# A change to a kernel

A Trainium2 kernel in Tile for eight cores. Each change is traced through the code before it is run; then its result is given, and at the end why.

## The inputs

From the reference program:

~~~python
D_MODEL = 1024
BATCH = 1
SEQ = 256
DEPTH = 1
GRID_W = 64
RET_HEADS = 4
RET_DK = 64
RET_DV = 64
NAT_HEADS = 4
NAT_DIM = 64
NAT_KH = 8
NAT_KW = 16
HGRN_HEADS = 4
HGRN_DK = 64
HGRN_DV = 64
DIFF_HEADS = 4
DIFF_DQK = 64
DIFF_DV = 128
N_BRANCH = 4
CHUNK = 64
Q_BLOCK = 128
N_EXPERTS = 64
TOP_K = 8
N_GROUPS = 8
TOPK_GROUPS = 4
EXPERT_HIDDEN = 256
SHARED_HIDDEN = 256
ROUTED_SCALE = 2.5
MOE_BLOCK = 128
EPS = 1e-5
MASK_VALUE = -1e30
ALPHA = (2.0 * DEPTH) ** 0.25
BETA = (8.0 * DEPTH) ** -0.25
RET_QK = RET_HEADS * RET_DK
RET_V = RET_HEADS * RET_DV
NAT_W = NAT_HEADS * NAT_DIM
HGRN_K = HGRN_HEADS * HGRN_DK
HGRN_V = HGRN_HEADS * HGRN_DV
DIFF_QK = DIFF_HEADS * 2 * DIFF_DQK
DIFF_V = DIFF_HEADS * DIFF_DV
SPLITS = (RET_QK, RET_QK, RET_V, RET_V,
          NAT_W, NAT_W, NAT_W,
          HGRN_K, HGRN_K, HGRN_K, HGRN_V, HGRN_V,
          DIFF_QK, DIFF_QK, DIFF_V)
IN_WIDTH = sum(SPLITS)
kernel_name = 'hybrid_gated_encoder_block'
def setup_float32(seed: int = 0) -> dict:
    key = jax.random.key(0)
    ks = iter(jax.random.split(key, 32))
    nrm = lambda shape, scale: scale * jax.random.normal(next(ks), shape, jnp.float32)
    L, D = DEPTH, D_MODEL
    return {
        'x': nrm((BATCH, SEQ, D), 1.0),
        'ln_in_g': 1.0 + nrm((D,), 0.02),
        'ln_in_b': nrm((D,), 0.02),
        'w_in': nrm((L, D, IN_WIDTH), D ** -0.5),
        'w_gate': nrm((L, D, N_BRANCH * D), D ** -0.5),
        'b_gate': nrm((L, N_BRANCH * D), 0.1),
        'w_br_ret': nrm((L, RET_V, D), RET_V ** -0.5),
        'w_br_nat': nrm((L, NAT_W, D), NAT_W ** -0.5),
        'w_br_hgrn': nrm((L, HGRN_V, D), HGRN_V ** -0.5),
        'w_br_diff': nrm((L, DIFF_V, D), DIFF_V ** -0.5),
        'w_out': nrm((L, D, D), BETA * D ** -0.5),
        'ret_gn': 1.0 + nrm((L, RET_HEADS, RET_DV), 0.02),
        'nat_rpb': nrm((L, NAT_HEADS, 2 * NAT_KH - 1, 2 * NAT_KW - 1), 0.1),
        'hgrn_lb': nrm((L, 2, HGRN_K), 1.0),
        'hgrn_gn': 1.0 + nrm((L, HGRN_HEADS, HGRN_DV), 0.02),
        'diff_lambda': nrm((L, 4, DIFF_DQK), 0.1),
        'diff_subln': 1.0 + nrm((L, DIFF_HEADS, DIFF_DV), 0.02),
        'ln1_g': 1.0 + nrm((L, D), 0.02),
        'ln1_b': nrm((L, D), 0.02),
        'w_router': nrm((L, D, N_EXPERTS), D ** -0.5),
        'router_bias': nrm((L, N_EXPERTS), 0.01),
        'w_e_gate': nrm((L, N_EXPERTS, D, EXPERT_HIDDEN), D ** -0.5),
        'w_e_up': nrm((L, N_EXPERTS, D, EXPERT_HIDDEN), D ** -0.5),
        'w_e_down': nrm((L, N_EXPERTS, EXPERT_HIDDEN, D), BETA * EXPERT_HIDDEN ** -0.5),
        'w_s_gate': nrm((L, D, SHARED_HIDDEN), D ** -0.5),
        'w_s_up': nrm((L, D, SHARED_HIDDEN), D ** -0.5),
        'w_s_down': nrm((L, SHARED_HIDDEN, D), BETA * SHARED_HIDDEN ** -0.5),
        'ln2_g': 1.0 + nrm((L, D), 0.02),
        'ln2_b': nrm((L, D), 0.02),
    }
def setup_float32(seed=0):
    import zlib
    import numpy as np
    out = dict(_drawn_inputs(seed))
    spreads = {}
    factors = {'ret_gn': 3.95,
     'nat_rpb': 3.574,
     'hgrn_gn': 4.619,
     'diff_subln': 3.894,
     'ln2_g': 3.112,
     'ln2_b': 2.739}
    for name, (base, spread) in spreads.items():
        noise = np.random.default_rng([zlib.crc32(name.encode()), seed]).standard_normal(out[name].shape)
        drawn = base * np.exp(spread * noise) if base else spread * noise
        out[name] = jnp.asarray(drawn.astype(out[name].dtype))
    for name, factor in factors.items():
        out[name] = (out[name] * factor).astype(out[name].dtype)
    return out
def setup_inputs():
    return {k: jnp.asarray(v).astype(jnp.bfloat16) for k, v in setup_float32(0).items()}
~~~

## The kernel

This version passes the check below. Parts that the changes do not touch are left out, as marked.

~~~python
import math
from contextlib import ExitStack
import concourse.bass as bass
from concourse import mybir
BF = mybir.dt.bfloat16
F32 = mybir.dt.float32
F16 = mybir.dt.float16
I32 = mybir.dt.int32
U16 = mybir.dt.uint16
AF = mybir.ActivationFunctionType
OP = mybir.AluOpType
AXX = mybir.AxisListType.X
G8 = [list(range(8))]
AX = ("core_a", "core_b", "hbm")
EPS = 1e-5
ALPHA = 2.0 ** 0.25
SL = 64
NB = 256 // SL - 1
NL = 6
SLOTS = [(0, 1024, 64), (256, 1280, 64), (2048, 3072, 128), (2304, 3136, 128), (768, 3584, 128),
         (2816, 3648, 128), (512, 1536, 64), (2560, 4096, 128), (1792, 4160, 128)]
def input_shard_spec():
    e = (None, AX, None, None)
    return {
        "w_e_gate": e, "w_e_up": e, "w_e_down": e,
        "w_br_ret": (None, None, AX), "w_br_nat": (None, None, AX),
        "w_br_hgrn": (None, None, AX), "w_br_diff": (None, None, AX),
        "w_out": (None, AX, None),
        "w_s_gate": (None, None, AX), "w_s_up": (None, None, AX), "w_s_down": (None, AX, None),
    }
def kernel(tc, ins, outs):
    with ExitStack() as st:
        _body(st, tc, ins, outs)
def _body(st, tc, ins, outs):
    nc = tc.nc
    V, A, PE, PL, SP = nc.vector, nc.scalar, nc.tensor, nc.gpsimd, nc.sync
    cp = st.enter_context(tc.sbuf_pool(name="cp", bufs=1))
    wk = st.enter_context(tc.sbuf_pool(name="wk", bufs=2))
    ps = st.enter_context(tc.psum_pool(name="ps", bufs=8))
    def T(shape, dt, name, tag=None):
        return cp.tile(shape, dt, name=name, tag=tag or name)
    def PS(name, dt=F32):
        return ps.tile([128, 512 if dt == F32 else 1024], dt, name=name, tag="ps")
# ... lines 44 to 48 left out
    ii = T([128, 64], I32, "ii")
    PL.iota(jj[:], [[0, 64]], base=0, channel_multiplier=1)
    PL.iota(ii[:].rearrange("p (a b) -> p a b", a=2), [[0, 2], [1, 32]], base=0, channel_multiplier=0)
    cji = T([128, 64], I32, "cji")
    PL.iota(cji[:], [[1, 64]], base=0, channel_multiplier=0)
    id16 = T([128, 128], F16, "id16")
    idb = T([128, 128], BF, "idb")
    warm = T([128, 256], F16, "warm")
    for i, v in enumerate((id16, idb)):
        V.memset(v[:], 0.0)
        tc.keep_in_program_order(PL.affine_select(out=v[:], in_=v[:], pattern=[[1, 128]], compare_op=OP.not_equal, fill=1.0, base=0, channel_multiplier=-1))
    V.memset(warm[:], 0.0)
    pin = tc.keep_in_program_order
    x_sb = T([128, 2, 1024], BF, "x_sb", "pm")
    for t in range(2):
        SP.dma_start(out=x_sb[:, t, :], in_=ins["x"][0, t * 128:(t + 1) * 128, :])
    rows = T([64, 128], BF, "rows")
    V.memset(rows[32:64, :], 0.0)
    A.dma_start(out=rows[0:8, :], in_=ins["ln_in_g"][:].rearrange("(k p) -> k p", p=128))
    A.dma_start(out=rows[8:16, :], in_=ins["ln_in_b"][:].rearrange("(k p) -> k p", p=128))
    xo = T([128, 256], BF, "xo")
    for t in range(2):
        A.dma_start(out=xo[t * 64:(t + 1) * 64, :], in_=ins["x"][0, bass.ds(pid * 16 + t * 128, 16), :].rearrange("pp (q j) -> q pp j", q=4))
    wall = T([128, 8, 6144], BF, "wall")
    weg = lambda e: wall[:, e, 0:2048].rearrange("p (k n) -> p k n", k=8)
    weu = lambda e: wall[:, e, 2048:4096].rearrange("p (k n) -> p k n", k=8)
    wed = lambda e: wall[:, e, 4096:6144].rearrange("p (k n) -> p k n", k=2)
    chain = []
    def bulk(out, in_, depth=4):
        d = SP.dma_start(out=out, in_=in_)
        if len(chain) >= depth:
            tc.add_manual_dep(d.ins, chain[-depth].ins.name,
                              mybir.DependencyInfo(mybir.DependencyClass.Sync, mybir.DependencyReason.DATA),
                              reason="limit the transfers in flight")
        chain.append(d)
    wq = wall[:, 7, 0:4608].rearrange("p (k s n) -> p k s n", k=8, s=9)
    for i in (2, 3, 8, 4, 5, 0, 1, 6, 7):
        a, b, m = SLOTS[i]
        off = h * 64 + a + isb * (b - a)
        if m == 128:
            off = off + isb * h * 64
        bulk(wq[:, :, i, :], ins["w_in"][0, :, bass.ds(off, 64)].rearrange("(k p) n -> p k n", p=128))
        if len(chain) == 4:
            SP.dma_start(out=rows[16:48, :], in_=ins["b_gate"][0].rearrange("(k p) -> k p", p=128))
# ... lines 93 to 114 left out
    def load_expert(e):
        for hf in range(2):
            ks = slice(hf * 4, hf * 4 + 4)
            bulk(weg(e)[:, ks, :], ins["w_e_gate"][0, e].rearrange("(k p) n -> p k n", p=128)[:, ks, :])
            bulk(weu(e)[:, ks, :], ins["w_e_up"][0, e].rearrange("(k p) n -> p k n", p=128)[:, ks, :])
        for hf in range(2):
            bulk(wed(e)[:, hf, :], ins["w_e_down"][0, e].rearrange("(k p) n -> p k n", p=128)[:, hf, :])
# ... lines 122 to 126 left out
    V.memset(nidb[:], 0.0)
    PL.affine_select(out=nidb[:], in_=nidb[:], pattern=[[1, 128]], compare_op=OP.not_equal, fill=-1.0, base=0, channel_multiplier=-1)
    antf = T([128, 128], F16, "antf")
    V.memset(antf[:], 0.0)
    PL.affine_select(out=antf[:], in_=antf[:], pattern=[[1, 128]], compare_op=OP.not_equal, fill=1.0, base=-127, channel_multiplier=1)
    anti = T([128, 128], BF, "anti")
    V.memset(anti[:], 0.0)
    for hb in range(2):
        PL.affine_select(out=anti[:], in_=anti[:], pattern=[[1, 128]], compare_op=OP.not_equal, fill=1.0, base=-63 - 128 * hb, channel_multiplier=1)
    ln8 = T([128, 1], F32, "ln8")
    V.memset(ln8[:], -math.log(8.0))
    hc4 = T([128, 4, 3], F32, "hc4")
    for i in range(4):
        lf, lb = math.log1p(-(2.0 ** (-5 - 2 * i))), math.log1p(-(2.0 ** (-6 - 2 * i)))
        V.memset(hc4[:, i, 0:1], (lf - lb) / 2)
        V.memset(hc4[:, i, 1:2], -(lf + lb) / 2)
        V.memset(hc4[:, i, 2:3], -8.0 * 2.0 ** (-2.0 * (i + 1)))
    hc = T([128, 3], F32, "hc")
    V.tensor_copy(hc[:].unsqueeze(1), hc4[:, bass.ds(h, 1), :])
    scr = wall[:, 5, :].bitcast(F32)
    dist = scr[:, 0:512].bitcast(I32)
    PL.iota(dist.rearrange("p (a b) -> p a b", a=2), [[-128, 2], [1, 256]], base=0, channel_multiplier=-1)
    bsi = T([128, 129], I32, "bsi")
    PL.iota(bsi[:, 0:128].rearrange("p (a b c) -> p a b c", a=2, b=4), [[64, 2], [0, 4], [1, 16]], base=0, channel_multiplier=0)
    PL.iota(bsi[:, 128:129], [[0, 1]], base=0, channel_multiplier=1)
    one16 = T([128, 128], F16, "one16")
    V.memset(one16[:], 1.0)
    tri = T([128, 128], F16, "tri")
    PL.affine_select(out=tri[:], in_=one16[:], pattern=[[1, 128]], compare_op=OP.is_gt, fill=0.0, base=0, channel_multiplier=-1)
    ioi = T([128, NB + 1, SL], I32, "ioi")
    PL.iota(ioi[:].rearrange("p a s -> p (a s)"), [[1, (NB + 1) * SL]], base=-1000, channel_multiplier=0)
    rpb = T([128, 2, 4, 64], BF, "rpb")
    for r in range(4):
        src = ins["nat_rpb"][0, bass.ds(h, 1), :, :]
        src = src.rearrange("o a b -> o (a b)")
        a0 = (7 - r) * 31 + 15 - 63
        src = _reap(src[:, a0:a0 + 64], [[1, 64], [31, 4], [1, 64]])
        PL.dma_start(out=rpb[64 * (r % 2):64 * (r % 2) + 64, r // 2, :, :], in_=src)
    dd = scr[:, 1024:1536]
    db = T([128, 512], BF, "db")
    PL.tensor_copy(dd, dist)
    A.activation(db[:], dd, AF.Abs, scale=hc[:, 2:3])
    ad = scr[:, 512:1024]
    dm = wall[:, 6, 4096:5120].bitcast(F32)
    A.activation(ad, dd, AF.Abs, scale=hc[:, 1:2])
    nb8 = T([128, 8, 64], BF, "nb8")
    PL.memset(nb8[:], -8e30)
    lamb = T([128, 256], BF, "lamb")
    PL.dma_start(out=lamb[:], in_=ins["diff_lambda"][0].rearrange("a b -> (a b)").unsqueeze(0).to_broadcast([128, 256]))
    vecs = T([128, 6, 256], BF, "vecs")
    for i, n in enumerate(["ln_in_g", "ln_in_b", "ln1_g", "ln1_b", "ln2_g", "ln2_b"]):
        src = ins[n][:] if n.startswith("ln_in") else ins[n][0]
        for t in range(2):
            PL.dma_start(out=vecs[t * 64:(t + 1) * 64, i, :], in_=_reap(src, [[256, 4], [0, 16], [1, 256]]))
    rbb = T([128, 64], BF, "rbb")
    PL.dma_start(out=rbb[:], in_=ins["router_bias"][0:1, :].to_broadcast([128, 64]))
    PL.tensor_scalar(dm, dd, hc[:, 0:1], None, op0=OP.mult)
    PL.tensor_tensor(dm, dm, ad, op=OP.subtract)
    wps = [PS("w0")]
    V.memset(wps[0][:, 0:1], 0.0)
    def keep_warm(n, rhs=None):
        w = wps[0]
        rhs = warm[:] if rhs is None else rhs
        for i in range(n):
            tc.keep_in_program_order(PE.matmul(w[:, 0:256], lhsT=warm[:, 0:128], rhs=rhs, start=True, stop=True))
    thr = T([128, NL - 1], F32, "thr")
    for lv in range(1, NL):
        V.memset(thr[:, lv - 1:lv], float(2 ** (lv - 1)))
    jl = T([128, 64], I32, "jl")
    V.tensor_scalar(jl[:], jj[:], 31, None, op0=OP.bitwise_and)
# ... lines 197 to 208 left out
    for t in range(2):
# ... lines 210 to 213 left out
        A.activation(rstd[:, t:t + 1], lnv[:, t:t + 1], AF.Exp, scale=-0.5)
        V.tensor_scalar(xn[:, t, :], x_sb[:, t, :], mv[:, t, 0:1], rstd[:, t:t + 1], op0=OP.subtract, op1=OP.mult)
    cols = T([128, 64], F32, "cols")
    hT = T([128, 8, 256], F16, "hT", "hT")
    where = {0: (0, 0), 1: (0, 1), 2: (0, 2), 3: (0, 3), 4: (2, 0), 5: (1, 0), 6: (1, 1), 7: (1, 2)}
    KO = (0, 5, 1, 2, 6, 3, 7, 4)
    hcol = T([128, 6], F32, "hcol")
    def head_col(i):
        colp2 = PS("colp2", BF)
        PE.transpose(colp2[:, 0:64], rows[:], idb[0:64, 0:64])
        V.tensor_copy(cols[:, 16:64], colp2[:, 16:64])
        if i == 0:
            V.tensor_scalar(hcol[:, 0:1], cols[:, bass.ds(h + 48, 1)], 0.8, None, op0=OP.mult)
        else:
            V.tensor_copy(hcol[:, 1:2], cols[:, bass.ds(h + 52, 1)])
        for b in range(4):
            PL.tensor_scalar(hcol[:, 2 + b:3 + b], cols[:, bass.ds(pid + (16 + b * 8), 1)], -1.0, None, op0=OP.mult)
    ybuf = T([128, 2, 256], F16, "ybuf")
    PL.memset(ybuf[:], 0.0)
    gate = T([128, 4, 256], F16, "gate")
    gps = [PS("gp0"), PS("gp1")]
    for g in gps:
        V.memset(g[:, 0:1], 0.0)
    def gate_mm(b, ks):
        for k in ks:
            tc.keep_in_program_order(PE.matmul(gps[b // 2][:, (b % 2) * 256:(b % 2 + 1) * 256], lhsT=wgt[:, k, b, :], rhs=hT[:, k, :],
                                               start=(k == 0), stop=(k == 7)))
    def gates(half):
        hb = slice(half * 2, half * 2 + 2)
        lg = scr[:, 2048:3072].rearrange("p (b n) -> p b n", b=4)
        for b in (half * 2, half * 2 + 1):
            A.activation(lg[:, b, :], gps[half][:, (b % 2) * 256:(b % 2 + 1) * 256], AF.Exp, bias=hcol[:, 2 + b:3 + b], scale=-1.0)
        A.activation(lg[:, hb, :], lg[:, hb, :], AF.Ln, bias=1.0)
        return A.activation(gate[:, hb, :], lg[:, hb, :], AF.Exp, scale=-1.0)
    def rms_tail(oall, g_col, out, mult, v):
        osq = wk.tile([128, 256], BF, name="osq", bufs=1)
        A.activation(osq[:], oall, AF.Square)
        msp = PS("msp")
        PE.matmul(msp[:, 0:256], lhsT=onesq[:, v, :], rhs=osq[:], start=True, stop=True)
        rs = wk.tile([128, 256], F32, name="rs", bufs=1)
        if mult is not None:
            tt = wk.tile([128, 256], F32, name="tt", tag="sg2", bufs=1)
            V.scalar_tensor_tensor(tt[:], oall, g_col, mult, op0=OP.mult, op1=OP.mult)
        A.activation(rs[:], msp[:, 0:256], AF.Ln, bias=epst[:])
        A.activation(rs[:], rs[:], AF.Exp, scale=-0.5)
        if mult is None:
            V.scalar_tensor_tensor(out, oall, g_col, rs[:], op0=OP.mult, op1=OP.mult)
        else:
            V.tensor_tensor(out, tt[:], rs[:], op=OP.mult)
    def proj(out, s, n, rhs_of_k):
        for k in KO:
            pin(PE.matmul(out, lhsT=wq[:, k, s:s + n, :].rearrange("p s n -> p (s n)"), rhs=rhs_of_k(k), start=(k == KO[0]), stop=(k == KO[-1])))
    bsel = T([128, 128], F32, "bsel")
    def own_stats(z, after=None):
        s6 = wk.tile([128, 6], F32, name="s6")
        bn = V.bn_stats(s6[:], z)
        if after is not None:
            tc.add_manual_dep(bn.ins, after.ins.name, mybir.DependencyInfo(mybir.DependencyClass.Sync, mybir.DependencyReason.DATA),
                              reason="not ahead of the arms")
        m2 = wk.tile([128, 2], F32, name="m2")
        V.bn_aggr(m2[:], s6[:])
        V.scalar_tensor_tensor(m2[:, 1:2], m2[:, 0:1], m2[:, 0:1], m2[:, 1:2], op0=OP.mult, op1=OP.add)
        return m2
    def own_norm(z, m2, g, b, outs_, warm=0):
        sp = PS("stp")
        tc.keep_in_program_order(PE.matmul(sp[:, 0:2], lhsT=bsel[:], rhs=m2[:], start=True, stop=True))
        keep_warm(warm)
        rs1 = wk.tile([128, 1], F32, name="rs1")
        pin(V.tensor_scalar(rs1[:], sp[:, 0:1], sp[:, 0:1], sp[:, 1:2], op0=OP.mult, op1=OP.subtract))
        zn = wk.tile([128, 256], F32, name="zn", tag="PQ6", bufs=1)
        A.activation(rs1[:], rs1[:], AF.Ln, bias=epst[:], scale=-1.0)
        pin(V.scalar_tensor_tensor(zn[:], z, sp[:, 0:1], g, op0=OP.subtract, op1=OP.mult))
        A.activation(rs1[:], rs1[:], AF.Exp, scale=-0.5)
        for o in outs_:
            V.scalar_tensor_tensor(o, zn[:], rs1[:], b, op0=OP.mult, op1=OP.add)
        return zn, rs1
    def split16(v, hl):
        V.tensor_copy(hl[0][:], v[:])
        V.tensor_tensor(hl[1][:], v[:], hl[0][:], op=OP.subtract)
    ah = T([128, 256], F32, "ah")
    ahl = [T([128, 256], F16, "ah_hi"), T([128, 256], F16, "ah_lo")]
    def own_in():
        b0 = V.tensor_scalar(bsi[:, 128:129], bsi[:, 128:129], 79, None, op0=OP.bitwise_and)
        bsf = T([128, 129], F32, "bsf")
        V.tensor_copy(bsf[:], bsi[:])
        V.tensor_scalar(bsel[:], bsf[:, 0:128], bsf[:, 128:129], 0.25, op0=OP.is_equal, op1=OP.mult)
        tc.add_manual_dep(b0.ins, after.ins.name, mybir.DependencyInfo(mybir.DependencyClass.Sync, mybir.DependencyReason.DATA),
                          reason="not ahead of the arms")
        return own_stats(xo[:], after)
    def own_in2():
        own_norm(xo[:], own_m2, vecs[:, 0, :], vecs[:, 1, :], [ah[:]], warm=18)
        V.tensor_scalar(ah[:], ah[:], ALPHA, None, op0=OP.mult)
        split16(ah, ahl)
    S32 = T([128, 2, 2, 32], F16, "S32")
    S128 = T([128, 2, 2, 128], F16, "S128")
    SX = T([128, 2, 128], F16, "SX")
    PL.memset(S32[:], 0.0)
    PL.memset(S128[:], 0.0)
    fwd = lambda k: hT[:, k, :]
    rev = lambda k: hT[:, k, ::-1]
    qk = T([64, 2, 256], F16, "qk")
    vt = T([128, 2, 192], F16, "vt")
    def front(n):
        keep_warm(n)
        colp = PS("colp", BF)
        PE.transpose(colp[:, 0:16], rows[0:16, :], idb[0:16, 0:16])
        V.tensor_copy(cols[:, 0:16], colp[:, 0:16])
        tps = [PS("tpv", F16), PS("tpa", F16), PS("tpw", F16)]
        for t in range(2):
            for k in KO:
                i, c = where[k]
                c0 = c * 256 + t * 128
                PE.transpose(tps[i][:, c0:c0 + 128], xn[:, t, k * 128:(k + 1) * 128], id16[:])
            keep_warm(6 if t == 0 else 4)
        for k in KO:
            i, c = where[k]
            i = tps[i][:, c * 256:c * 256 + 256]
            if k < 5:
                pin(V.tensor_scalar(hT[:, k, :], i, cols[:, k:k + 1], cols[:, 8 + k:9 + k], op0=OP.mult, op1=OP.add))
            else:
                pin(A.activation(hT[:, k, :], i, AF.Identity, bias=cols[:, 8 + k:9 + k], scale=cols[:, k:k + 1]))
        qp0 = PS("qp0")
        proj(qp0[:, 0:256], 2, 2, fwd)
        return qp0
    with tc.If(pid < 4) as arm:
        qp = [front(14)]
        gt = wk.tile([128, 64], F32, name="gt", bufs=1)
        pin(V.tensor_tensor(gt[:], ii[:], jl[:], op=OP.is_gt))
        xf = wk.tile([128, 64], F32, name="xf", bufs=1)
        V.tensor_copy(xf[:], xr[:])
        V.tensor_tensor(xf[:], xf[:], gt[:], op=OP.mult)
        lm = wk.tile([128, NL, 64], U16, name="lm", bufs=1)
        V.tensor_scalar(lm[:, 0, :], xr[:], 0.0, None, op0=OP.is_equal)
        V.tensor_tensor(lm[:, 1:NL, :], xf[:].unsqueeze(1).to_broadcast([128, NL - 1, 64]),
                        thr[:].unsqueeze(2).to_broadcast([128, NL - 1, 64]), op=OP.is_ge)
        fp = PS("fp")
        for k in KO:
            for d, r in enumerate((fwd, rev)):
                pin(PE.matmul(fp[64 * d:64 * d + 64, 0:256], lhsT=wq[:, k, 8, :], rhs=r(k), start=(k == KO[0]), stop=(k == KO[-1]), skip_group_check=True))
        qp.append(PS("qp1"))
        proj(qp[1][:, 0:256], 4, 2, fwd)
        fe = scr[:, 2048:2816]
        def sig(i, step, src=None, p=slice(0, 128)):
            o = fe[p, i * 256:(i + 1) * 256]
            if step == 1:
                pin(A.activation(o, o, AF.Ln, bias=1.0))
            else:
                pin(A.activation(o, o if src is None else src, AF.Exp, scale=-1.0))
        sig(0, 0, qp[0][0:64, 0:256], slice(0, 64))
        sig(0, 0, _reap(qp[0][64:128, 255:256], [qp[0][64:128, 0:1].ap[0], [-1, 256]]), slice(64, 128))
        sig(0, 1)
        sig(2, 0, fp[:, 0:256])
        sig(0, 2)
        sig(2, 1)
        sig(2, 2)
        uu, sg = fe[:, 0:256], fe[:, 256:512]
        q0 = wk.tile([128, 256], F16, name="q0", bufs=1)
        PQ = [wk.tile([128, 2, 256], F16, name=f"PQ{i}", tag=f"PQ{i}", bufs=1) for i in range(8)]
        QL, PR = [p[:, 0, :] for p in PQ], [p[:, 1, :] for p in PQ]
        pin(V.tensor_scalar(QL[0], uu, -1.0, 1.0, op0=OP.mult, op1=OP.add))
        tots = [uu]
        def next_tot():
            lv = len(tots) - 1
            nt = wk.tile([128, 128 >> lv], F32, name=f"tot{lv}", bufs=1)
            tv = tots[-1].rearrange("p (n s) -> p n s", s=2)
            pin(V.tensor_tensor(nt[:], tv[:, :, 0], tv[:, :, 1], op=OP.mult))
            tots.append(nt[:])
        next_tot()
        next_tot()
        pin(V.tensor_tensor(q0[:], fp[:, 0:256], fe[:, 512:768], op=OP.mult))
        pin(V.tensor_tensor(PR[0], q0[:], uu, op=OP.mult))
        rp = PS("rp")
        proj(rp[0:64, 0:256], 0, 1, fwd)
        proj(rp[0:64, 256:512], 1, 1, fwd)
        head_col(1)
        vp = PS("vp")
        for t in range(2):
            for k in range(8):
                PE.matmul(vp[:, t * 192:t * 192 + 128], lhsT=hT[:, k, t * 128:(t + 1) * 128],
                          rhs=wq[:, k, 6:8, :].rearrange("p s n -> p (s n)"), start=(k == 0), stop=(k == 7))
        def values():
            pin(A.copy(vt[:, :, 0:128], vp[:, 0:384].rearrange("p (a b) -> p a b", a=2)[:, :, 0:128]))
            vr = PS("vr")
            for t in range(2):
                PE.matmul(vr[:, t * 64:t * 64 + 64], lhsT=antf[:], rhs=vt[:, 1 - t, 64:128], start=True, stop=True)
            return lambda: pin(A.copy(vt[:, :, 128:192], vr[:, 0:128].rearrange("p (a b) -> p a b", a=2)))
        def decays():
            pin(A.activation(dm, dm, AF.Exp, bias=ln8[:]))
            PL.affine_select(out=dm.rearrange("p (a b) -> p a b", a=2), in_=dm.rearrange("p (a b) -> p a b", a=2), pattern=[[-128, 2], [1, 256]],
                             compare_op=OP.not_equal, fill=0.25, base=0, channel_multiplier=-1)
        def small_level(lv, K, Q):
            for d in range(2):
                lp = PS(f"lp{d}")
                ln = slice(64 * d, 64 * d + 64)
                for t in range(2):
                    for b in range(4):
                        c0 = t * 128 + b * 32
                        PE.matmul(lp[32 * b:32 * b + 32, t * 32:(t + 1) * 32], lhsT=K[ln, c0:c0 + 32], rhs=Q[ln, c0:c0 + 32],
                                  start=True, stop=True, skip_group_check=True)
                pend.append((d, lv, lp))
        def take(todo):
            for d, lv, lp in todo:
                pin(V.copy_predicated(S32[:, d].rearrange("p t i -> p (t i)"), lm[:, lv, :], lp[:, 0:64]))
        pend = []
        gate_mm(0, range(8))
        small_level(0, QL[0], q0[:])
        for lv in range(8):
            B = 1 << lv
            K, Q = QL[lv], PR[lv]
            todo = list(pend)
            pend.clear()
            if lv < 5:
                small_level(lv + 1, K, Q)
            elif lv == 5:
                for d in range(2):
                    lp = PS(f"lp{d}")
# ... lines 430 to 435 left out
                    for m in range(2):
                        (A.copy if d == 0 else V.tensor_copy)(S128[64 * m:64 * m + 32, d, :, 64 * m + 32:64 * m + 64],
                                                              lp[64 * m:64 * m + 32, 0:64].rearrange("p (t i) -> p t i", t=2))
            elif lv == 6:
                for d in range(2):
                    lp = PS(f"lp{d}")
                    ln = slice(64 * d, 64 * d + 64)
                    for t in range(2):
                        PE.matmul(lp[0:64, t * 64:(t + 1) * 64], lhsT=K[ln, t * 128:t * 128 + 64], rhs=Q[ln, t * 128 + 64:t * 128 + 128],
                                  start=True, stop=True, skip_group_check=True)
                    (A.copy if d == 0 else V.tensor_copy)(S128[0:64, d, :, 64:128], lp[0:64, 0:128].rearrange("p (t i) -> p t i", t=2))
            else:
                for d in range(2):
                    lp = PS(f"lp{d}")
                    ln = slice(64 * d, 64 * d + 64)
                    PE.matmul(lp[:, 0:128], lhsT=K[ln, 0:128], rhs=Q[ln, 128:256], start=True, stop=True)
                    (A.copy if d == 0 else V.tensor_copy)(SX[:, d, :], lp[:, 0:128])
            gate_mm(1 + lv // 4, range(lv % 4 * 2, lv % 4 * 2 + 2))
            if lv == 5:
                sp_ = PS("sp_")
                for t in range(2):
                    PE.matmul(sp_[:, t * 256:(t + 1) * 256], lhsT=qk[:, 1, t * 128:(t + 1) * 128], rhs=qk[:, 0, :], start=True, stop=True)
            if lv == 7:
                break
            nb = 128 // B
            pq = lambda l, o, du: _reap(PQ[l][:, 0, o:256], [PQ[l][:].ap[0], [256 + du, 2], [2 * B, nb], [1, B]])
            tot = tots[lv]
            tf = _reap(tot[:, 1:2], [tot.ap[0], [-1, 2], [2, nb], [0, B]])
            pin(V.tensor_tensor(pq(lv + 1, 0, B), pq(lv, 0, B), tf, op=OP.mult))
            pin((V.tensor_copy if lv < 3 else A.copy)(pq(lv + 1, B, -B), pq(lv, B, -B)))
            if lv < 4:
                next_tot()
            if lv == 0:
                sig(1, 0, qp[1][:, 0:256])
                pin(A.copy(qk[:].rearrange("p a b -> p (a b)"), rp[0:64, :]))
            elif lv == 1:
                sig(1, 1)
                sig(1, 2)
                rest = values()
            elif lv == 2:
                rest()
            elif lv == 3:
                pin(V.tensor_tensor(sg, sg, qp[1][:, 0:256], op=OP.mult))
                decays()
            take(todo)
            if lv == 5:
                for b in range(4):
                    PL.tensor_copy(S128[32 * b:32 * b + 32, :, :, 32 * b:32 * b + 32].rearrange("p d t i -> p (d t) i"),
                                   S32[32 * b:32 * b + 32, :, :, :].rearrange("p d t i -> p (d t) i"))
        s16 = wk.tile([128, 512], F16, name="s16", bufs=1)
        V.tensor_tensor(s16[:], sp_[:], dm, op=OP.mult)
        op_ = PS("op_")
        for t in range(2):
            PE.matmul(op_[0:64, 0:256], lhsT=vt[:, t, 0:64], rhs=s16[:, t * 256:(t + 1) * 256], start=(t == 0), stop=(t == 1))
        for half in range(2):
            o = op_[64:128, half * 128:(half + 1) * 128]
            for d in range(2):
                t = half if d == 0 else 1 - half
                vs = slice(64 + 64 * d, 128 + 64 * d)
                step = 1 if d == 0 else -1
                PE.matmul(o, lhsT=vt[:, t, vs], rhs=S128[:, d, t, ::step], start=(d == 0), stop=(d == 1 and t == 0), skip_group_check=True)
                if t == 1:
                    PE.matmul(o, lhsT=vt[:, 0, vs], rhs=SX[:, d, ::step], start=False, stop=(d == 1), skip_group_check=True)
        keep_warm(3)
        oall = op_[:, 0:256]
        rms_tail(oall, hcol[:, 1:2], ybuf[:, 0, :], sg, 0)
        gate_mm(3, range(8))
    with arm.Else():
        qp = [front(4), PS("qp1")]
        proj(qp[1][:, 0:256], 4, 2, fwd)
        cpi = wk.tile([128, 1], I32, name="cpi", bufs=1)
        pin(V.tensor_copy(cpi[:], jj[:, 0:1]))
        V.tensor_scalar(cpi[:], cpi[:], 63, None, op0=OP.bitwise_and)
        cpf = wk.tile([128, 1], F32, name="cpf", bufs=1)
        V.tensor_copy(cpf[:], cpi[:])
        V.tensor_scalar(cpf[:], cpf[:], -1.0, 55.0, op0=OP.mult, op1=OP.add)
        V.tensor_scalar(cpf[:], cpf[:], 0.0, 48.0, op0=OP.max, op1=OP.min)
        cjf = wk.tile([128, 64], F32, name="cjf", bufs=1)
        pin(V.tensor_copy(cjf[:], cji[:]))
        V.tensor_scalar(cjf[:], cjf[:], cpf[:], None, op0=OP.subtract)
        c1 = wk.tile([128, 64], F32, name="c1", bufs=1)
        V.tensor_scalar(c1[:], cjf[:], 0.0, None, op0=OP.is_ge)
        cm = wk.tile([128, 64], U16, name="cm", bufs=1)
        V.scalar_tensor_tensor(cm[:], cjf[:], 16.0, c1[:], op0=OP.is_lt, op1=OP.mult)
        r8 = wk.tile([128, 8, 64], BF, name="r8", tag="PQ4", bufs=1)
        pin(A.mul(r8[:], rpb[:].rearrange("p a b c -> p (a b) c"), 8.0))
        V.copy_predicated(nb8[:], cm[:].unsqueeze(1).to_broadcast([128, 8, 64]), r8[:])
        lp_ = wk.tile([128, 2, 64], F32, name="lp_", bufs=1)
        lv4 = lamb[:].rearrange("p (a b c) -> p a b c", a=2, b=2)
        pin(V.tensor_tensor(lp_[:], lv4[:, :, 0, :], lv4[:, :, 1, :], op=OP.mult))
        ls = wk.tile([128, 2], F32, name="ls", bufs=1)
        V.tensor_reduce(ls[:], lp_[:], axis=AXX, op=OP.add)
        A.activation(ls[:], ls[:], AF.Exp)
        lam = wk.tile([128, 1], F32, name="lam", bufs=1)
        V.scalar_tensor_tensor(lam[:], ls[:, 0:1], 0.2, ls[:, 1:2], op0=OP.add, op1=OP.subtract)
        dqk = wk.tile([128, 2, 256], F16, name="dqk", bufs=1)
        A.copy(dqk[:, 0, :], qp[0][:, 0:256])
        V.tensor_copy(dqk[:, 1, :], qp[1][:, 0:256])
        sc = [PS(f"sc{m}") for m in range(2)]
        for m in range(2):
            pin(PE.matmul(sc[m][:], lhsT=nidb[:], rhs=db[:], start=True, stop=False, skip_group_check=True))
        for t in range(2):
            for m in range(2):
                ln = slice(64 * m, 64 * m + 64)
                pin(PE.matmul(sc[m][:, t * 256:(t + 1) * 256], lhsT=dqk[ln, 0, t * 128:t * 128 + 128], rhs=dqk[ln, 1, :],
                              start=False, stop=(t == 1), skip_group_check=True))
        rp = PS("rp")
        proj(rp[0:64, 0:256], 0, 1, fwd)
        proj(rp[0:64, 256:512], 1, 1, fwd)
        pin(A.copy(qk[:].rearrange("p a b -> p (a b)"), rp[0:64, :]))
        sc.append(PS("sc2"))
        pin(PE.matmul(sc[2][:], lhsT=anti[:], rhs=nb8[:].rearrange("p a b -> p (a b)"), start=True, stop=False, skip_group_check=True))
        for t in range(2):
            pin(PE.matmul(sc[2][:, t * 256:(t + 1) * 256], lhsT=qk[:, 0, t * 128:t * 128 + 128], rhs=qk[:, 1, :],
                          start=False, stop=(t == 1), skip_group_check=True))
        vp = PS("vp")
        for t in range(2):
            for k in range(8):
                PE.matmul(vp[:, t * 192:t * 192 + 192], lhsT=hT[:, k, t * 128:(t + 1) * 128],
                          rhs=wq[:, k, 6:9, :].rearrange("p s n -> p (s n)"), start=(k == 0), stop=(k == 7))
        A.copy(vt[:].rearrange("p a b -> p (a b)"), vp[:, 0:384])
        head_col(0)
        for b in range(2):
            gate_mm(b, range(8))
        mx = wk.tile([128, 3, 2], F32, name="mx", bufs=1)
        rsum = wk.tile([128, 3, 2], F32, name="rsum", bufs=1)
        ex = [wk.tile([128, 2, 256], F16, name=f"ex{m}", tag=f"PQ{m}", bufs=1) for m in range(3)]
        for m in range(3):
            V.tensor_reduce(mx[:, m, :], sc[m][:].rearrange("p (a b) -> p a b", a=2), axis=AXX, op=OP.max)
            V.tensor_scalar(mx[:, m, :], mx[:, m, :], -0.125, None, op0=OP.mult)
            for t in range(2):
                A.activation(ex[m][:, t, :], sc[m][:, t * 256:(t + 1) * 256], AF.Exp, bias=mx[:, m, t:t + 1], scale=0.125,
                             accum_out=rsum[:, m, t:t + 1])
            V.reciprocal(rsum[:, m, :], rsum[:, m, :])
        V.tensor_scalar(rsum[:, 1, :], rsum[:, 1, :], lam[:], None, op0=OP.mult)
        pT = wall[:, 6, 5120:6144].bitcast(F16).rearrange("p (a b c) -> p a b c", a=2, b=2)
        for w, m in enumerate((0, 2)):
            tpp = PS("tpp", F16)
            for t in range(2):
                if m == 0:
                    V.tensor_scalar(ex[1][:, t, :], ex[1][:, t, :], rsum[:, 1, t:t + 1], None, op0=OP.mult)
                    V.scalar_tensor_tensor(ex[0][:, t, :], ex[0][:, t, :], rsum[:, 0, t:t + 1], ex[1][:, t, :], op0=OP.mult, op1=OP.subtract)
                else:
                    V.tensor_scalar(ex[2][:, t, :], ex[2][:, t, :], rsum[:, 2, t:t + 1], None, op0=OP.mult)
                for jt in range(2):
                    PE.transpose(tpp[:, jt * 256 + t * 128:jt * 256 + t * 128 + 128], ex[m][:, t, jt * 128:(jt + 1) * 128], id16[:])
            (V.tensor_copy if w == 0 else A.copy)(pT[:, w, :, :].rearrange("p a b -> p (a b)"), tpp[:, 0:512])
        pv = PS("pv")
        pn = PS("pn")
        for jt in range(2):
            PE.matmul(pv[:, 0:256], lhsT=vt[:, jt, 64:192], rhs=pT[:, 0, jt, :], start=(jt == 0), stop=(jt == 1))
        for jt in range(2):
            PE.matmul(pn[0:64, 0:256], lhsT=vt[:, jt, 0:64], rhs=pT[:, 1, jt, :], start=(jt == 0), stop=(jt == 1))
        V.tensor_copy(ybuf[0:64, 1, :], pn[0:64, 0:256])
        rms_tail(pv[:, 0:256], hcol[:, 0:1], ybuf[:, 0, :], None, 1)
        for b in range(2, 4):
            gate_mm(b, range(8))
    yall = T([128, 8, 2, 256], F16, "yall", "yall")
    with tc.collective(replica_groups=G8, shared_outs=[yall[:]], sems=1) as cc:
        (r0,) = cc.sems
        i0 = cc.remote_dma_broadcast_einops(yall[:, :, 0, :], ybuf[:, 0, :], remote_sem=r0, repeat="R p f -> S p R f")
        i1 = cc.remote_dma_broadcast_einops(yall[0:64, :, 1, :], ybuf[0:64, 1, :], remote_sem=r0, repeat="R p f -> S p R f")
        cc.wait_inc(r0, 32, acquire=[yall[:]])
    keep_warm(26)
    after = gates(0)
    gates(1)
    own_m2 = own_in()
    for e in range(5, 8):
        load_expert(e)
    mb = [[PS("mb0"), PS("mb1")] for t in range(2)]
    for t in range(2):
        ts = slice(t * 128, t * 128 + 128)
        for c in range(4):
# ... lines 609 to 613 left out
        for c in range(4):
            pin(PE.matmul(mb[t][1][:, 128:256], lhsT=wD[:, c, :], rhs=yall[:, 4 + c, 0, ts], start=(c == 0), stop=(c == 3), skip_group_check=True))
    keep_warm(6)
    m16 = T([128, 256], F16, "m16")
    def to_owners(name, evac, mid, res):
# ... lines 619 to 629 left out
        for i, v in enumerate(rs_):
            PE.matmul(sm[:, 0:256], lhsT=id16[:], rhs=v, start=(i == 0), stop=(i == len(rs_) - 1))
        return sm
    def evac_m(pm):
        tt_ = lambda *a, **k: tc.keep_in_program_order(V.tensor_tensor(*a, **k))
        for t in range(2):
            ts = slice(t * 128, t * 128 + 128)
            mg = [wk.tile([128, 2, 128], F16, name=f"mg{a}") for a in range(2)]
# ... lines 638 to 641 left out
            for n in range(2):
                pp = PS("pmp")
                PE.matmul(pp[:], lhsT=m16[:, ts], rhs=wo[:, n * 512:(n + 1) * 512], start=True, stop=True)
                (A.copy if (n == 0 or t == 0) else V.tensor_copy)(pm[:, t, n * 512:(n + 1) * 512], pp[:])
    sm = to_owners("1", evac_m, own_in2, ahl)
    h16 = T([128, 256], F16, "h16")
# ... lines 648 to 719 left out
    ssl = wk.tile([32, 256], F16, name="ssl", bufs=1)
    A.activation(ssl[:], sgp[0:32, 0:256], AF.Silu)
    shid = wk.tile([32, 256], F16, name="shid", bufs=1)
    pin(V.tensor_tensor(shid[:], sgp[32:64, 0:256], ssl[:], op=OP.mult))
    D = [[PS(f"D{t}{n}") for n in range(2)] for t in range(2)]
    def shared_down():
        for t in range(2):
            for n in range(2):
                PE.matmul(D[t][n][:], lhsT=shid[:, t * 128:(t + 1) * 128], rhs=wsd[:, n * 512:(n + 1) * 512],
                          start=True, stop=False, skip_group_check=True)
# ... lines 730 to 739 left out
    P = T([128, 2, 8, SL], F16, "P")
# ... lines 741 to 754 left out
        V.max_index(out=idx[:], in_max=top[:], in_values=cnt[:, 0:8])
# ... lines 756 to 769 left out
    PT = T([128, 4, 2, 128], F16, "PT")
    def gather(hf):
        for k2 in range(4):
            gp_ = PS("gps")
            for kk in range(2):
                k = k2 * 2 + kk
                for t in range(2):
                    PE.matmul(gp_[:, kk * 4 * SL:(kk + 1) * 4 * SL], lhsT=htm[:, t, k * 128:(k + 1) * 128],
                              rhs=P[:, t, 4 * hf:4 * hf + 4, :].rearrange("p e s -> p (e s)"), start=(t == 0), stop=(t == 1))
            (A.copy if k2 % 2 == 0 else V.tensor_copy)(xg[:, hf, 2 * k2:2 * k2 + 2, :].rearrange("p k n -> p (k n)"), gp_[:, 0:8 * SL])
# ... lines 780 to 794 left out
    def gate_up(p):
# ... lines 796 to 804 left out
        sl = wk.tile([128, 4 * SL], F32, name="sl", tag=f"PQ{p % 2}", bufs=1)
        A.activation(sl[:], gu[:, 0:4 * SL], AF.Silu)
        hids[p] = wk.tile([128, 2, 2, SL], F16, name="hid", tag=f"PQ{2 + p % 2}", bufs=1)
        V.tensor_tensor(hids[p][:].rearrange("p a b c -> p (a b c)"), gu[:, 4 * SL:8 * SL], sl[:], op=OP.mult)
    def down(p):
        ys[p] = wk.tile([128, 1024], F16, name="y", tag=f"y{p % 2}", bufs=1)
        for n in range(2):
            yp = PS("yp")
            for ht in range(2):
                for i in range(2):
                    PE.matmul(yp[SL * i:SL * i + SL, :], lhsT=hids[p][:, i, ht, :], rhs=wed(2 * p + i)[:, ht, n * 512:(n + 1) * 512],
                              start=(ht == 0), stop=(ht == 1), skip_group_check=True)
            if n == 0:
                V.tensor_scalar(ys[p][0:2 * SL, 0:512], yp[0:2 * SL, :], wsl[0:2 * SL, p:p + 1], None, op0=OP.mult)
            else:
                A.activation(ys[p][0:2 * SL, 512:1024], yp[0:2 * SL, :], AF.Copy, scale=wsl[0:2 * SL, p:p + 1])
    def scatter(p, last):
        for t in range(2):
            for n in range(2):
                PE.matmul(D[t][n][:], lhsT=PT[0:2 * SL, p, t, :], rhs=ys[p][0:2 * SL, n * 512:(n + 1) * 512], start=False, stop=last, skip_group_check=True)
    def extra_steps(e, blk, wt=None):
        X = {}
        W = lambda a, b: wall[:, bass.ds(e, 1), a:b].rearrange("p a n -> p (a n)") if wt is None else wt[a // 2048][:, a % 2048:a % 2048 + b - a]
        def w1(shape, dt, name):
            return wk.tile(shape, dt, name=name, tag=name + ("" if wt is None else "s"), bufs=1)
        def pick():
            P2 = X["P2"] = w1([128, 2, SL], F16, "P2")
            io = iom[:, bass.ds(blk, 1), :].rearrange("p a s -> p (a s)")
            V.tensor_tensor(P2[:], io.unsqueeze(1).to_broadcast([128, 2, SL]), pos[:, :, bass.ds(e, 1)].to_broadcast([128, 2, SL]), op=OP.is_equal)
            X["c2"] = w1([128, 2], F16, "c2")
            V.tensor_copy(X["c2"][:].unsqueeze(2), cl16[:, :, bass.ds(e, 1)])
# ... lines 836 to 866 left out
        def dn():
            y2 = X["y"] = w1([SL, 1024], F16, "y2")
            for n in range(2):
                yp = PS("yp")
                for ht in range(2):
                    o0 = 4096 + ht * 1024 + n * 512
                    PE.matmul(yp[0:SL, :], lhsT=X["hid"][:, ht, :], rhs=W(o0, o0 + 512),
                              start=(ht == 0), stop=(ht == 1))
                if n == 0:
                    V.tensor_scalar(y2[:, 0:512], yp[0:SL, :], X["ws"][:], None, op0=OP.mult)
                else:
                    A.activation(y2[:, 512:1024], yp[0:SL, :], AF.Copy, scale=X["ws"][:])
        def back():
            for t in range(2):
                for n in range(2):
                    PE.matmul(D[t][n][:], lhsT=X["PT"][:, t * 128:(t + 1) * 128], rhs=X["y"][:, n * 512:(n + 1) * 512], start=False, stop=False, skip_group_check=True)
# ... lines 883 to 919 left out
    def evac_f(pm):
        for t in range(2):
            for n in range(2):
                (V.tensor_copy if n == 0 else A.copy)(pm[:, t, n * 512:(n + 1) * 512], D[t][n][:])
        tc.keep_in_program_order(A.preload_act_table_set("natural_log_exp_and_others"))
    def keep_warm2():
        wps[0] = PS("w1")
        keep_warm(14)
# ... lines 928 to 936 left out
def _reap(ap, dims):
    return bass.AP(tensor=ap.tensor, offset=ap.offset, ap=[list(d) for d in dims], runtime_checks=ap.runtime_checks)
~~~

## The check

Each version is built for the chip and then run in the instruction-level simulator with its race detector on. The run must end, and the outputs must be finite and agree with the reference within bounds. A version can fail by a data race, a semaphore race, a deadlock, NaN or inf, wrong values, a read of memory that it has not written, or a refusal by the build. The simulator fills memory that was never written with NaN and refuses most reads of bytes that still belong to an earlier tile. Tile gives a tile its slot at its first write; tiles of one tag take their slots in the order in which the code first writes them, while other ready work may be reordered; a deadlock over slots is found when the kernel is built. The race detector takes semaphore waits and drains, with what follows from them, as order. Queue order serves between TensorE's matmuls and transposes, except in the row-tile case below; on another engine it does not order a compute instruction's write after an earlier compute instruction's read, whatever the distance. It also counts as data races, when nothing orders them, two engines on one PSUM bank and 32-partition quadrant, reads included; two matmuls from different row tiles of one tiling mode into one bank and quadrant; and two Pool instructions in which different Q7 cores both read or both write the same 16 partitions, the cores being counted from each operand's start partition. A wait on an engine's compute instruction covers its earlier compute instructions. Most reads of SBUF or PSUM bytes last written under another tensor's name are refused, padding included.

## Change 1, to the kernel above

~~~diff
--- before.py
+++ after.py
@@ -59,6 +59,11 @@
         tc.keep_in_program_order(PL.affine_select(out=v[:], in_=v[:], pattern=[[1, 128]], compare_op=OP.not_equal, fill=1.0, base=0, channel_multiplier=-1))
     V.memset(warm[:], 0.0)
     pin = tc.keep_in_program_order
+    ybuf = T([128, 2, 256], F16, "ybuf")
+    S32 = T([128, 2, 2, 32], F16, "S32")
+    S128 = T([128, 2, 2, 128], F16, "S128")
+    for v in (ybuf, S32, S128):
+        V.memset(v[:], 0.0)
     x_sb = T([128, 2, 1024], BF, "x_sb", "pm")
     for t in range(2):
         SP.dma_start(out=x_sb[:, t, :], in_=ins["x"][0, t * 128:(t + 1) * 128, :])
@@ -146,6 +151,8 @@
     scr = wall[:, 5, :].bitcast(F32)
     dist = scr[:, 0:512].bitcast(I32)
     PL.iota(dist.rearrange("p (a b) -> p a b", a=2), [[-128, 2], [1, 256]], base=0, channel_multiplier=-1)
+    dd = scr[:, 1024:1536]
+    PL.tensor_copy(dd, dist)
     bsi = T([128, 129], I32, "bsi")
     PL.iota(bsi[:, 0:128].rearrange("p (a b c) -> p a b c", a=2, b=4), [[64, 2], [0, 4], [1, 16]], base=0, channel_multiplier=0)
     PL.iota(bsi[:, 128:129], [[0, 1]], base=0, channel_multiplier=1)
@@ -162,13 +169,13 @@
         a0 = (7 - r) * 31 + 15 - 63
         src = _reap(src[:, a0:a0 + 64], [[1, 64], [31, 4], [1, 64]])
         PL.dma_start(out=rpb[64 * (r % 2):64 * (r % 2) + 64, r // 2, :, :], in_=src)
-    dd = scr[:, 1024:1536]
     db = T([128, 512], BF, "db")
-    PL.tensor_copy(dd, dist)
     A.activation(db[:], dd, AF.Abs, scale=hc[:, 2:3])
     ad = scr[:, 512:1024]
     dm = wall[:, 6, 4096:5120].bitcast(F32)
     A.activation(ad, dd, AF.Abs, scale=hc[:, 1:2])
+    PL.tensor_scalar(dm, dd, hc[:, 0:1], None, op0=OP.mult)
+    PL.tensor_tensor(dm, dm, ad, op=OP.subtract)
     nb8 = T([128, 8, 64], BF, "nb8")
     PL.memset(nb8[:], -8e30)
     lamb = T([128, 256], BF, "lamb")
@@ -180,8 +187,6 @@
             PL.dma_start(out=vecs[t * 64:(t + 1) * 64, i, :], in_=_reap(src, [[256, 4], [0, 16], [1, 256]]))
     rbb = T([128, 64], BF, "rbb")
     PL.dma_start(out=rbb[:], in_=ins["router_bias"][0:1, :].to_broadcast([128, 64]))
-    PL.tensor_scalar(dm, dd, hc[:, 0:1], None, op0=OP.mult)
-    PL.tensor_tensor(dm, dm, ad, op=OP.subtract)
     wps = [PS("w0")]
     V.memset(wps[0][:, 0:1], 0.0)
     def keep_warm(n, rhs=None):
@@ -228,8 +233,6 @@
             V.tensor_copy(hcol[:, 1:2], cols[:, bass.ds(h + 52, 1)])
         for b in range(4):
             PL.tensor_scalar(hcol[:, 2 + b:3 + b], cols[:, bass.ds(pid + (16 + b * 8), 1)], -1.0, None, op0=OP.mult)
-    ybuf = T([128, 2, 256], F16, "ybuf")
-    PL.memset(ybuf[:], 0.0)
     gate = T([128, 4, 256], F16, "gate")
     gps = [PS("gp0"), PS("gp1")]
     for g in gps:
@@ -304,11 +307,7 @@
         own_norm(xo[:], own_m2, vecs[:, 0, :], vecs[:, 1, :], [ah[:]], warm=18)
         V.tensor_scalar(ah[:], ah[:], ALPHA, None, op0=OP.mult)
         split16(ah, ahl)
-    S32 = T([128, 2, 2, 32], F16, "S32")
-    S128 = T([128, 2, 2, 128], F16, "S128")
     SX = T([128, 2, 128], F16, "SX")
-    PL.memset(S32[:], 0.0)
-    PL.memset(S128[:], 0.0)
     fwd = lambda k: hT[:, k, :]
     rev = lambda k: hT[:, k, ::-1]
     qk = T([64, 2, 256], F16, "qk")
@@ -384,13 +383,11 @@
         pin(V.tensor_tensor(PR[0], q0[:], uu, op=OP.mult))
         rp = PS("rp")
         proj(rp[0:64, 0:256], 0, 1, fwd)
-        proj(rp[0:64, 256:512], 1, 1, fwd)
-        head_col(1)
         vp = PS("vp")
-        for t in range(2):
+        def values_mm(t):
             for k in range(8):
-                PE.matmul(vp[:, t * 192:t * 192 + 128], lhsT=hT[:, k, t * 128:(t + 1) * 128],
-                          rhs=wq[:, k, 6:8, :].rearrange("p s n -> p (s n)"), start=(k == 0), stop=(k == 7))
+                pin(PE.matmul(vp[:, t * 192:t * 192 + 128], lhsT=hT[:, k, t * 128:(t + 1) * 128],
+                              rhs=wq[:, k, 6:8, :].rearrange("p s n -> p (s n)"), start=(k == 0), stop=(k == 7)))
         def values():
             pin(A.copy(vt[:, :, 0:128], vp[:, 0:384].rearrange("p (a b) -> p a b", a=2)[:, :, 0:128]))
             vr = PS("vr")
@@ -415,7 +412,6 @@
             for d, lv, lp in todo:
                 pin(V.copy_predicated(S32[:, d].rearrange("p t i -> p (t i)"), lm[:, lv, :], lp[:, 0:64]))
         pend = []
-        gate_mm(0, range(8))
         small_level(0, QL[0], q0[:])
         for lv in range(8):
             B = 1 << lv
@@ -450,7 +446,12 @@
                     ln = slice(64 * d, 64 * d + 64)
                     PE.matmul(lp[:, 0:128], lhsT=K[ln, 0:128], rhs=Q[ln, 128:256], start=True, stop=True)
                     (A.copy if d == 0 else V.tensor_copy)(SX[:, d, :], lp[:, 0:128])
-            gate_mm(1 + lv // 4, range(lv % 4 * 2, lv % 4 * 2 + 2))
+            if lv == 0:
+                proj(rp[0:64, 256:512], 1, 1, fwd)
+            elif lv < 3:
+                values_mm(lv - 1)
+            elif lv < 7:
+                gate_mm((lv - 3) // 2, range((lv - 3) % 2 * 4, (lv - 3) % 2 * 4 + 4))
             if lv == 5:
                 sp_ = PS("sp_")
                 for t in range(2):
@@ -467,16 +468,19 @@
                 next_tot()
             if lv == 0:
                 sig(1, 0, qp[1][:, 0:256])
-                pin(A.copy(qk[:].rearrange("p a b -> p (a b)"), rp[0:64, :]))
             elif lv == 1:
                 sig(1, 1)
                 sig(1, 2)
+            elif lv == 2:
+                pin(A.copy(qk[:].rearrange("p a b -> p (a b)"), rp[0:64, :]))
+            elif lv == 3:
                 rest = values()
-            elif lv == 2:
+                pin(V.tensor_tensor(sg, sg, qp[1][:, 0:256], op=OP.mult))
+                head_col(1)
+            elif lv == 4:
+                decays()
+            elif lv == 5:
                 rest()
-            elif lv == 3:
-                pin(V.tensor_tensor(sg, sg, qp[1][:, 0:256], op=OP.mult))
-                decays()
             take(todo)
             if lv == 5:
                 for b in range(4):
@@ -498,7 +502,9 @@
                     PE.matmul(o, lhsT=vt[:, 0, vs], rhs=SX[:, d, ::step], start=False, stop=(d == 1), skip_group_check=True)
         keep_warm(3)
         oall = op_[:, 0:256]
+        gate_mm(2, range(4))
         rms_tail(oall, hcol[:, 1:2], ybuf[:, 0, :], sg, 0)
+        gate_mm(2, range(4, 8))
         gate_mm(3, range(8))
     with arm.Else():
         qp = [front(4), PS("qp1")]
@@ -561,8 +567,8 @@
         rsum = wk.tile([128, 3, 2], F32, name="rsum", bufs=1)
         ex = [wk.tile([128, 2, 256], F16, name=f"ex{m}", tag=f"PQ{m}", bufs=1) for m in range(3)]
         for m in range(3):
-            V.tensor_reduce(mx[:, m, :], sc[m][:].rearrange("p (a b) -> p a b", a=2), axis=AXX, op=OP.max)
-            V.tensor_scalar(mx[:, m, :], mx[:, m, :], -0.125, None, op0=OP.mult)
+            pin(V.tensor_reduce(mx[:, m, :], sc[m][:].rearrange("p (a b) -> p a b", a=2), axis=AXX, op=OP.max))
+            pin(V.tensor_scalar(mx[:, m, :], mx[:, m, :], -0.125, None, op0=OP.mult))
             for t in range(2):
                 A.activation(ex[m][:, t, :], sc[m][:, t * 256:(t + 1) * 256], AF.Exp, bias=mx[:, m, t:t + 1], scale=0.125,
                              accum_out=rsum[:, m, t:t + 1])
@@ -590,13 +596,14 @@
         rms_tail(pv[:, 0:256], hcol[:, 0:1], ybuf[:, 0, :], None, 1)
         for b in range(2, 4):
             gate_mm(b, range(8))
+        keep_warm(6)
     yall = T([128, 8, 2, 256], F16, "yall", "yall")
     with tc.collective(replica_groups=G8, shared_outs=[yall[:]], sems=1) as cc:
         (r0,) = cc.sems
         i0 = cc.remote_dma_broadcast_einops(yall[:, :, 0, :], ybuf[:, 0, :], remote_sem=r0, repeat="R p f -> S p R f")
         i1 = cc.remote_dma_broadcast_einops(yall[0:64, :, 1, :], ybuf[0:64, 1, :], remote_sem=r0, repeat="R p f -> S p R f")
         cc.wait_inc(r0, 32, acquire=[yall[:]])
-    keep_warm(26)
+    keep_warm(20)
     after = gates(0)
     gates(1)
     own_m2 = own_in()
~~~

### Trace

1. The diff in order:
- `ybuf`, `S32`, `S128` are created early and zeroed by `V.memset`; the three `PL.memset` lines go.
- `PL.tensor_copy(dd, dist)` moves up behind the iota of `dist`. Both `dm` instructions move up behind the `ad` activation.
- If arm: the second `rp` projection moves to lv 0. The `vp` matmuls become pinned `values_mm(t)` at lv 1 and 2. `gate_mm(0)` and `gate_mm(1)` move to lv 3 to 6, and gate 2 goes behind the loop.
- The `qk` copy moves from lv 0 to 2, `values()` from 1 to 3, `rest()` from 2 to 5, `decays()` from 3 to 4. `head_col(1)` moves into lv 3.
- Else arm: `mx` instructions are pinned, and `keep_warm(6)` is added at its end; the warm-up of 26 becomes 20.

2. Early zeroing. Does anything read these tiles before a write, or lose the zeros? The names, shapes and tags are the same, one slot each in `cp`, so no space changes. `S32` is next touched by `copy_predicated` in `take`, `S128` by the lv 5 and 6 copies, `ybuf` by `rms_tail`, the Else arm's copy of `pn` and the broadcast. In the If arm `ybuf[0:64, 1, :]` is only ever the zeros, and the broadcast sends exactly that slice. An fp16 memset to SBUF is legal on VectorE. The writer engine changed, and the tracked dependencies follow the new writer. Closed.

3. `dd` and `dm`. `dist` is `scr[:, 0:512]`, `ad` 512:1024, `dd` 1024:1536, so they are disjoint. The copy stands behind the iota. `PL.tensor_scalar(dm, dd, hc[:, 0:1], ...)` reads `hc`, written by `V.tensor_copy(hc...)` above it. `PL.tensor_tensor(dm, dm, ad, ...)` stands behind `A.activation(ad, ...)`. Between the new and the old place only `nb8`, `lamb`, `vecs` and `rbb` are written, none of them in `wall`. All operands of these moved Pool instructions start at partition 0, so each Q7 core keeps its own 16 partitions; the Trainium skill's warning about consecutive Pool instructions concerns partitions another core wrote. Pool now waits for ScalarE earlier, but the activation needs only `dd` and `hc`, so no cycle arises.

4. Data order in the If arm. `rp[0:64, 256:512]` is written at lv 0, and `A.copy(qk...)` at lv 2 reads both halves. `qk` is first read by `sp_` at lv 5. `vp` takes t = 0 at lv 1 and t = 1 at lv 2; `values()` at lv 3 reads columns 0:128 and 192:320, exactly those written. `rest` is bound at lv 3 and called at lv 5; `vt[:, :, 128:192]` is read after the loop. `dm` is finished at lv 4 and read by `s16`. `sg` still passes `sig(1, 0)` at lv 0 and steps 1 and 2 at lv 1, before its product at lv 3. `hcol[:, 1:2]` is written at lv 3 and read in `rms_tail`. Every consumer stands behind its producer.

5. Accumulation groups. The Trainium skill's PSUM page says a group's first matmul clears the bits of the whole bank over its quadrants. Could one open group be cleared by another? `gate_mm((lv - 3) // 2, ...)` gives lv 3: gate 0, k 0-3; lv 4: gate 0, k 4-7; lv 5: gate 1, k 0-3; lv 6: gate 1, k 4-7. At lv 7 neither branch runs. Gate 2 runs k 0-3, then k 4-7 after `rms_tail`, then gate 3. The two gates of a bank write one tile, and Tile keeps its matmuls in queue order, so gate 0 ends before gate 1 opens in `gp0`, and gate 2 before gate 3 in `gp1`. Each gets all eight k, with start at 0 and stop at 7. In `vp`, t = 0 ends at lv 1 before t = 1 starts at lv 2, again in one tile. In `rp` the first projection is complete before the second. The `msp` matmul between the halves of gate 2 goes to its own bank. No open group is cleared.

6. PSUM slots, the place where a move can close a cycle. Eight slots; `w0`, `gp0`, `gp1` stay, so five rotate.
- Before the loop: `qp0`, `fp`, `qp1`, `rp`. `qp0` and `fp` end at the `sig` calls and `q0`. Then `lp0`, `lp1` of level 0 are written, with `qp1`, `rp` live: four.
- lv 0: level 1 needs two; the first takes the fifth slot, the second needs `take` of level 0. That waits only on level 0 matmuls and VectorE work, which needs no level 1 matmul.
- lv 1: level 2 and then `vp`. With `qp1`, `rp` and both level 1 tiles live, one slot is free; `lp1` of level 2 and `vp` need `take` of level 1. The VectorE instructions ahead of it are the `pq` product, the copy and `next_tot`, none reading `vp`. The set becomes `qp1`, `rp`, two of level 2, `vp`: five.
- lv 2: level 3 gets slots from the `qk` copy (which frees `rp`) and from `take` of level 2. Neither waits on level 3.

7. lv 3 is the tightest: `qp1`, `vp`, two of level 3, and the first of level 4 make five. The second of level 4 gets the slot of `vp`, freed by the `vt` copy, whose matmuls were at lv 1 and 2. `vr` gets that of `qp1`, freed by the `sg` product. `colp2` then needs `take` of level 3, written below `head_col(1)`. Does `take` wait for `colp2`? It reads `lm` and the level 3 tiles. The VectorE copies of `head_col` are not pinned, so `take` can go first while `colp2` has no slot. A cycle would need the pinning to hold an instruction behind unpinned ones too; the printed lines do not show that. Likewise at lv 1, pinned matmuls precede a pinned `take`; that binds only if the order spans engines. Open as a small risk.

8. lv 4: `vr`, two of level 4, `colp2` and one of level 5 make five; the last gets `colp2`'s slot after its copy, or one from `take`. lv 5: `vr`, two of level 5 and two new ones; `sp_` gets a slot after the copies into `S128`, which wait on nothing later. (The lv 5 matmul lines are left out.) `rest()` frees `vr`. lv 6 and 7 have room beside `sp_`.

9. Bank conflicts. `rp` and `vp` are now written or held longer, but each read by ScalarE or VectorE follows the last matmul into that bank and is ordered by the tracked dependency. `gp0` and `gp1` are read only in `gates`, after the arms.

10. Else arm. The pinned `mx` instructions read `sc[m]`, whose matmuls are all above. The scaling depends on the reduction, and m runs 0, 1, 2, so the pinned order agrees with the data. The unpinned `reciprocal` may go between. `sc[2]` needs a slot from the `dqk` copies, above `mx`. `keep_warm(6)` writes `w0` with `warm` only. No fault.

11. Weighing: no access loses its producer, and no group or bank rule breaks. The riskiest new access is the first write of `colp2` at lv 3, which waits for `take` of level 3; it is closed by `pin(V.copy_predicated(S32[:, d]...` reading only `lm` and `lp`. The forecast is a pass, with deadlock over slots as the remaining doubt.

Verdict before the run: it passes the check (chance of passing: 75 in 100).

### Result

The version deadlocked.

~~~text
concourse.bass_interp.DeadlockException: Deadlock detected!
Tile colp2_615 (needed by I-616, InstMatmult from kernel.py::228) is waiting for a slot of tag 'ps' of pool 'ps' (bufs=8); all of that tag's slots are held by gp0_324, gp1_325, lp0_551, lp0_584, lp1_560, lp1_593, vr_611, w0_286.
If the tiles on a line above must be live at the same time, raise bufs= for their tag or give some of them another tag.
Core 0, ins I-617, InstTensorCopy from kernel.py::229 deadlocked waiting for instruction I-616, InstMatmult from kernel.py::228 to complete in instruction I-617
Core 0, ins I-618, InstTensorCopy from kernel.py::233 deadlocked waiting for instruction I-617, InstTensorCopy from kernel.py::229 to complete in instruction I-618
Core 0, ins I-619, InstTensorScalarPtr from kernel.py::235 deadlocked waiting for instruction I-617, InstTensorCopy from kernel.py::229 to complete in instruction I-619
Core 0, ins I-620, InstTensorScalarPtr from kernel.py::235 deadlocked waiting for instruction I-617, InstTensorCopy from kernel.py::229 to complete in instruction I-620
Core 0, ins I-623, InstCopyPredicated from kernel.py::413 deadlocked waiting for instruction I-618, InstTensorCopy from kernel.py::233 to start in instruction I-623
Core 0, ins I-624, InstCopyPredicated from kernel.py::413 deadlocked waiting for instruction I-623, InstCopyPredicated from kernel.py::413 to start in instruction I-624
Core 0, ins I-626, InstMatmult from kernel.py::408 deadlocked waiting for instruction I-616, InstMatmult from kernel.py::228 to start in instruction I-626
Core 0, ins I-627, InstMatmult from kernel.py::408 deadlocke
~~~

## Trying a fix

Step 7 named this cycle but left it open; the message closes it. At lv 3 the eight slots hold `w0`, `gp0`, `gp1`, `vr_611`, `lp0_551` and `lp1_560` of level 3, and `lp0_584` and `lp1_593` of level 4. The transpose I-616 needs a ninth for `colp2`. I-617 copies `colp2`, and I-618 writes `hcol[:, 1:2]` from it. The pinned `copy_predicated` I-623, which would release level 3, waits for I-618 to start, so a pin does hold an instruction behind an earlier unpinned one. The change's `head_col(1)` at lv 3, above `take(todo)`, sets this off. The last line is cut. The repair tried here puts level 3's release ahead of `colp2` in VectorE's order. Calling `head_col(1)` directly after `take(todo)` does so and keeps it at lv 3.

~~~diff
--- before.py
+++ after.py
@@ -477,5 +477,4 @@
                 rest = values()
                 pin(V.tensor_tensor(sg, sg, qp[1][:, 0:256], op=OP.mult))
-                head_col(1)
             elif lv == 4:
                 decays()
@@ -483,4 +482,6 @@
                 rest()
             take(todo)
+            if lv == 3:
+                head_col(1)
             if lv == 5:
                 for b in range(4):
~~~

Both level 3 tiles are now released before `colp2` is written. Then `vr`, two level 4 tiles, `colp2` and `lp0` of level 5 fill the five rotating slots; `lp1` of level 5 takes the slot that the VectorE copy of `colp2` frees, and that copy waits on nothing later. At lv 5 `sp_` waits only for the copies into `S128`, likely safe despite the left-out matmuls. `hcol` is still written before `rms_tail`. A fault hidden behind the deadlock is the remaining doubt. Chance of passing: 85 in 100.

The patched version passed the check.

The pass confirms that putting `take(todo)` ahead of `head_col(1)` removes the deadlock; the patched version was not run on a chip. It cures the fault: the pinned `take` no longer stands behind a reader of `colp2`, so level 3's slots can come free while `colp2` waits for one. One released tile is enough for `colp2`; its first write need not wait for both. It gives up no part of the change and keeps `head_col(1)` at lv 3. The forecast's word on `sp_` leaned partly on left-out lines. Before the loop, where `head_col(1)` used to stand, is another place.

## Why change 1 failed

The deciding rule comes from the message: a pinned instruction waits for an earlier unpinned one of its engine to start. So code order between a `colp2` reader on VectorE and the pinned `copy_predicated` decides whether the slots can come free.

Before the change, `head_col(1)` stood ahead of every `lp` tile.

The build stops while the instructions are being ordered, so no program exists and nothing reaches a chip.

The trace in hindsight. Step 7 reached the exact place and dismissed it: "The VectorE copies of `head_col` are not pinned, so `take` can go first while `colp2` has no slot." Nothing printed says that a pin spares an unpinned neighbour above it. Its slot count was right, so everything hung on that overtaking.

Step 11 then called the place closed, though step 7 had left it "open". The data inputs of `copy_predicated` were checked, not its place in the VectorE order. Step 8 starts from `colp2` already having its slot at lv 4, which the failing version never reaches. In the patched version `take(todo)` stands first, and no overtaking is needed.

To carry over. When a change moves a tile's first write to a place where every slot of its tag may be held, check that the instruction freeing the next slot is not pinned behind an instruction of the same engine that waits for that new tile, even an unpinned one.
